# A change to a kernel

A Trainium2 kernel in Tile. Each change is traced through the code before it is run; then its result is given, and at the end why.

## The inputs

From the reference program:

~~~python
D_MODEL = 1024
BATCH = 1
SEQ = 512
DEPTH = 1
N_POOL_GROUPS = 4
POOL_GROUP_DIM = 128
POOL_WIDTH = N_POOL_GROUPS * POOL_GROUP_DIM
POOL_WINDOWS = (2, 4, 8, 16)
ATT_HEADS = 4
ATT_QK_DIM = 64
ATT_V_DIM = 2 * ATT_QK_DIM
ATT_QK_WIDTH = ATT_HEADS * 2 * ATT_QK_DIM
ATT_WIDTH = ATT_HEADS * ATT_V_DIM
Q_BLOCK = 128
REC_HEADS = 4
REC_K_DIM = 128
REC_V_DIM = 128
REC_K_WIDTH = REC_HEADS * REC_K_DIM
REC_WIDTH = REC_HEADS * REC_V_DIM
REC_CHUNK = 64
N_BRANCHES = 3
FFN_HIDDEN = ((math.ceil(8 * D_MODEL / 3) + 255) // 256) * 256
NORM_EPS = 1e-6
IN_SIZES = (
    POOL_WIDTH,
    ATT_QK_WIDTH, ATT_QK_WIDTH, ATT_WIDTH,
    REC_K_WIDTH, REC_K_WIDTH, REC_K_WIDTH,
    REC_WIDTH, REC_WIDTH,
    N_BRANCHES * D_MODEL,
)
IN_COLS = (POOL_WIDTH + 2 * ATT_QK_WIDTH + ATT_WIDTH + 3 * REC_K_WIDTH
           + 2 * REC_WIDTH + N_BRANCHES * D_MODEL)
kernel_name = "hybrid_pool_diffattn_hgrn2_encoder"
_drawn_inputs = setup_inputs
def setup_inputs(seed: int = 0) -> dict:
    key = jax.random.key(seed)
    ks = jax.random.split(key, 21)
    f32 = jnp.float32
    nrm = lambda k, shape: jax.random.normal(k, shape, f32)
    return {
        "x": nrm(ks[0], (BATCH, SEQ, D_MODEL)),
        "norm1_g": 1.0 + 0.02 * nrm(ks[1], (DEPTH, D_MODEL)),
        "w_in": nrm(ks[2], (DEPTH, D_MODEL, IN_COLS)) * D_MODEL ** -0.5,
        "pool_w": nrm(ks[3], (DEPTH, N_POOL_GROUPS, POOL_GROUP_DIM, POOL_GROUP_DIM)) * POOL_GROUP_DIM ** -0.5,
        "pool_scale": 1.0 + 0.1 * nrm(ks[4], (DEPTH, POOL_WIDTH)),
        "lam_q1": 0.1 * nrm(ks[5], (DEPTH, ATT_QK_DIM)),
        "lam_k1": 0.1 * nrm(ks[6], (DEPTH, ATT_QK_DIM)),
        "lam_q2": 0.1 * nrm(ks[7], (DEPTH, ATT_QK_DIM)),
        "lam_k2": 0.1 * nrm(ks[8], (DEPTH, ATT_QK_DIM)),
        "diff_norm_g": 1.0 + 0.02 * nrm(ks[9], (DEPTH, ATT_V_DIM)),
        "hgrn_lb": 0.5 * nrm(ks[10], (2, DEPTH, REC_K_WIDTH)),
        "hgrn_norm_g": 1.0 + 0.02 * nrm(ks[11], (DEPTH, REC_V_DIM)),
        "w_up_pool": nrm(ks[12], (DEPTH, POOL_WIDTH, D_MODEL)) * POOL_WIDTH ** -0.5,
        "w_up_attn": nrm(ks[13], (DEPTH, ATT_WIDTH, D_MODEL)) * ATT_WIDTH ** -0.5,
        "w_up_rec": nrm(ks[14], (DEPTH, REC_WIDTH, D_MODEL)) * REC_WIDTH ** -0.5,
        "w_out": nrm(ks[15], (DEPTH, D_MODEL, D_MODEL)) * D_MODEL ** -0.5,
        "norm2_g": 1.0 + 0.02 * nrm(ks[16], (DEPTH, D_MODEL)),
        "w_ffn_in": nrm(ks[17], (DEPTH, D_MODEL, 2 * FFN_HIDDEN)) * D_MODEL ** -0.5,
        "w_ffn_out": nrm(ks[18], (DEPTH, FFN_HIDDEN, D_MODEL)) * FFN_HIDDEN ** -0.5,
        "final_norm_g": 1.0 + 0.02 * nrm(ks[19], (D_MODEL,)),
    }
def setup_inputs(seed=0):
    import zlib
    import numpy as np
    out = dict(_drawn_inputs(seed))
    spreads = {}
    factors = {'lam_q1': 64.0,
     'lam_k2': 3.634,
     'diff_norm_g': 6.507,
     'hgrn_norm_g': 22.987,
     'norm2_g': 4.542,
     'final_norm_g': 8.061,
     'pool_scale': 3.42}
    for name, (base, spread) in spreads.items():
        noise = np.random.default_rng([zlib.crc32(name.encode()), seed]).standard_normal(out[name].shape)
        drawn = base * np.exp(spread * noise) if base else spread * noise
        out[name] = __import__('jax').numpy.asarray(drawn.astype(out[name].dtype))
    for name, factor in factors.items():
        out[name] = (out[name] * factor).astype(out[name].dtype)
    return out
~~~

## The kernel

This version passes the check below. Parts that the changes do not touch are left out, as marked.

~~~python
from contextlib import ExitStack, contextmanager
from itertools import islice
import numpy as np
import concourse.bass as bass
import concourse.tile as tile
from concourse import mybir
from concourse.masks import make_identity
from concourse._compat import with_exitstack
F32 = mybir.dt.float32
F32R = mybir.dt.float32r
U8 = mybir.dt.uint8
AF = mybir.ActivationFunctionType
ALU = mybir.AluOpType
PSUM = bass.MemoryType.PSUM
P = 128
S = 512
D = 1024
NB = S // P
KT = D // P
# ... lines 20 to 27 left out
def strided(t, offset, dims):
    return bass.AP(tensor=t.tensor, offset=t.offset + offset, ap=[list(t.ap[0])] + [list(d) for d in dims])
# ... lines 30 to 65 left out
def encoder_kernel(ctx: ExitStack, tc: tile.TileContext, x, norm1_g, w_in, pool_w, pool_scale,
# ... lines 67 to 74 left out
    def mm(out_, lhsT, rhs, start, stop, chain=False):
# ... lines 76 to 80 left out
        pipe.t += max(0.107, n * 0.0004167 + 0.002) if rhs.dtype == F32R else max(0.216, n * 0.001667 + 0.004)
    def transpose(out_, in_, idn):
        tc.keep_in_program_order(nc.tensor.transpose(out_, in_, idn))
        pipe.t += 0.108
    def pad(where, nbytes, name):
        where.tile([P, nbytes // 4], F32, name=name, bufs=1)
    pad(ctx.enter_context(pool("top", side="right")), 192, "top")
    const = ctx.enter_context(pool("const"))
    wraw = ctx.enter_context(pool("wraw", 2))
    wsp = ctx.enter_context(pool("wsp", 3))
    small = ctx.enter_context(pool("small", 5))
    psum = ctx.enter_context(pool("psum", 3, space=PSUM))
    def bank(name, shape=(P, 512)):
        return psum.tile(list(shape), F32, name=name, bufs=2 if name == "tp" else 3)
    x2d = x[0]
    xblk = x2d.rearrange("(b p) d -> b p d", p=P)
    warm = const.tile([P, 1], F32, name="warm")
    nc.vector.memset(warm, 0.0)
    warmed = nc.scalar.activation(out=warm, in_=warm, func=AF.Exp).ins
    ident = const.tile([P, P], F32, name="ident")
    make_identity(nc, ident)
    fixed = const.tile([P, 2], F32, name="fixed")
    onesD, minus1 = fixed[:, 0:1], fixed[:, 1:2]
    nc.vector.memset(onesD, 1.0 / P)
    nc.vector.memset(minus1, -1.0)
    mhalf = const.tile([P, 8], F32, name="mhalf")
    nc.vector.memset(mhalf, -0.5)
    masks = const.tile([P, len(LEVELS), P], U8, name="masks")
    vcol = const.tile([P, 14], F32, name="vcol")
    gain_a = const.tile([P, 1], F32, name="gain_a")
    lb = const.tile([P, 8], F32, name="lb")
    om = const.tile([P, 8], F32, name="om")
    nlam = const.tile([P, 1], F32, name="nlam")
    pscale = vcol[:, 0:4]
    gain_r = vcol[:, 13:14]
    def pow_mhalf(dst, src):
        return nc.gpsimd.tensor_tensor(out=dst, in0=src, in1=mhalf[:, :src.shape[1]], op=ALU.pow).ins
    def rsqrt_eps(dst, mean):
        ms = small.tile([P, 8], F32, name="ms")[:, :mean.shape[1]]
        eng = nc.vector if mean.space == PSUM else nc.gpsimd
        eng.tensor_scalar(out=ms, in0=mean, scalar1=1.0, scalar2=EPS, op0=ALU.mult, op1=ALU.add)
        return pow_mhalf(dst, ms)
    LAST, FF = {}, {}
    class Chunk:
        def __init__(self, src, a, b, where=None):
            self.src, self.a, self.b, self.raw, self.left, self.where = src, a, b, None, 0, where
        def ready(self):
            return self.where is None or self.where in LAST
        def load(self):
            self.raw = (LAST[self.where] if self.where else wraw).tile([P, self.a, self.b], F32, name="raw")
            return nc.sync.dma_start(out=self.raw, in_=self.src).ins
    class Part:
        def __init__(self, chunk, view, a, b, wpool=None, skip=0):
            self.chunk, self.view, self.a, self.b, self.wpool, self.skip = chunk, view, a, b, wpool, skip
            chunk.left += 1
        def ready(self):
            return True
        def split(self):
            self.hi, self.lo = split_w(self.view(self.chunk.raw), self.a, self.b, self.wpool, self.skip)
            self.chunk.left -= 1
    def split_w(view, a, b, wpool=None, skip=0):
# ... lines 142 to 148 stand in the diff
        def __init__(self):
            self.jobs, self.chunks, self.parts = [], [], []
            self.i = self.c = self.p = 0
            self.held = 0
            self.loaded = None
        limit = 3
        def add(self, parts, body):
            self.jobs.append((parts, body))
            for p in parts:
                if p not in self.parts:
                    self.parts.append(p)
                if p.chunk not in self.chunks:
                    self.chunks.append(p.chunk)
        def pump(self, need=()):
            while True:
                live = [c for c in self.chunks[:self.c] if c.left and not c.where]
                if self.c < len(self.chunks) and len(live) < 2 and self.chunks[self.c].ready():
                    with tc.issue_after(self.loaded) if self.loaded else ExitStack():
                        self.loaded = self.chunks[self.c].load()
                    self.c += 1
                    continue
                if self.p < len(self.parts):
                    p = self.parts[self.p]
                    if p.ready() and p.chunk.raw is not None and (p in need or p.wpool or self.held < self.limit):
                        p.split()
                        self.held += 0 if p.wpool else 1
                        self.p += 1
                        continue
                return
        def stream(self, n):
            for parts, body in islice(self.jobs, self.i, self.i + n):
                self.i += 1
                self.pump(parts)
                yield from body(*parts)
                later = [p for ps, _ in self.jobs[self.i:self.i + 1] for p in ps]
                self.held -= sum(1 for p in parts if p not in later and not p.wpool)
                self.pump()
    jobs = Jobs()
    class PairChunk:
        def __init__(self, src1, src2):
            self.srcs, self.raw, self.left = (src1, src2), None, 0
            self.where = None
        def ready(self):
            return self.where is None or self.where in LAST
        def load(self):
            self.raw = (LAST[self.where] if self.where else wraw).tile([P, 2, KT, P], F32, name="raw")
            self.sums = None
            for c, src in enumerate(self.srcs):
                last = nc.sync.dma_start(out=self.raw[:, c], in_=src).ins
            return last
        def add(self, where=None, after=((), ())):
            half = KT // 2 * P
            sums = self.sums = (LAST["ws"].tile([P, 4, half], F32, name="sums", bufs=1)
                                if where is None else FF["hid0"][:, where:where + 4, :])
            w11, w12 = strided(self.raw, 0, [[1, half]]), strided(self.raw, half, [[1, half]])
            with behind(after[0]):
                nc.vector.tensor_tensor(out=strided(sums, 0, [[2 * half, 2], [1, half]]),
                                        in0=strided(self.raw, 0, [[3 * half, 2], [1, half]]),
                                        in1=strided(self.raw, 2 * half, [[0, 2], [1, half]]), op=ALU.add)
            with behind(after[1]):
# ... lines 209 to 211 left out
    def behind(after):
        with ExitStack() as st:
            for i in after:
                st.enter_context(tc.issue_after(i))
            yield
    class PairPart:
# ... lines 218 to 221 left out
        def ready(self):
            after = self.chunk.after[self.which]
            return (after is None or after in FF) and (self.which in (0, 3) or "ws" in LAST)
        def split(self):
            y1 = FF.get("y1", ()) if self.which == 1 else ()
            with behind(FF.get(self.chunk.after[self.which], ()) + y1):
                self.sums_and_split()
        def sums_and_split(self):
            k = KT // 2
            if self.which in (1, 2):
                if self.chunk.sums is None:
                    self.chunk.add()
                view = self.chunk.sums[:, 2:4] if self.which == 1 else self.chunk.sums[:, 0:2]
                hi = LAST["ws"].tile([P, 2, k * P], F32R, name="shi")
                nc.scalar.copy(out=hi, in_=view)
                lo = LAST["ws"].tile([P, 2, k * P], F32R, name="slo")
                on_dve = nc.vector.tensor_tensor(out=lo, in0=view, in1=hi.bitcast(F32), op=ALU.subtract).ins
                FF.setdefault(f"s12_{self.chunk.name}", (on_dve,))
# ... lines 240 to 247 left out
    def pair_parts(name, src1, src2, after=(None,) * 4, skip=0):
        ch = PairChunk(src1, src2)
        ch.name = name
        ch.after = after
        return [PairPart(ch, i, skip) for i in range(4)]
    def product(ps, part, n, r, start):
        terms = [(part.hi, r[0]), (part.hi, r[1]), (part.lo, r[0])]
        for i, (w, m) in enumerate(terms):
            for k in range(KT // 2):
                mm(ps, w[:, n, k, :], m[:, k, :], start and i == 0 and k == 0,
# ... lines 258 to 260 left out
    class Forms:
        def __init__(self, hT):
            h, t = KT // 2, S // 2
            blocks = {n: tuple(x[:, a * h:a * h + h, b * t:b * t + t] for x in hT)
                      for n, a, b in (("r11", 0, 0), ("r12", 0, 1), ("r21", 1, 0), ("r22", 1, 1))}
            self.__dict__.update(blocks)
        def make(self, pool_, full, v):
# ... lines 268 to 276 left out
            def dve(form, **kw):
                with tc.issue_after(last[0]) if last[0] else ExitStack():
                    last[0] = form(**kw).ins
            def done(i):
                on_act = nc.scalar.copy(out=hi[:, i], in_=v[i]).ins
                setattr(self, order[i], (hi[:, i], lo[:, i]))
                dve(tt, out=lo[:, i], in0=v[i], in1=hi[:, i].bitcast(F32), op=ALU.subtract)
                return on_act, last[0]
            tt, stt = nc.vector.tensor_tensor, nc.vector.scalar_tensor_tensor
            for c in (slice(0, P), slice(P, t)):
                r11, r12, r22, v0, v1, v2 = (x[:, :, c] for x in (f["r11"], f["r12"], f["r22"], *v[:3]))
                dve(tt, out=v0, in0=r22, in1=r12, op=ALU.subtract)
                last[0] = LAST["hT_lo"] if c.start == 0 else last[0]
# ... lines 290 to 296 left out
    class SplitForms(Forms):
        def stream(self, pool_, work):
# ... lines 299 to 308 left out
            def parts(i, n, v):
                nc.scalar.copy(out=hi[:, i], in_=v)
# ... lines 311 to 323 left out
            yield step
            stt(out=n2, in0=d, scalar=-1.0, in1=n2, op0=ALU.mult, op1=ALU.subtract)
            yield step
            parts(1, "n2", n2)
            yield step
            n4 = total("r21")
            yield step
            parts(0, "d", d)
            yield step
            stt(out=n4, in0=n2, scalar=-1.0, in1=n4, op0=ALU.mult, op1=ALU.subtract)
            yield step
            parts(3, "n4", n4)
    def col_parts(w, nk, c0, ncols, step=None):
        v = w.rearrange("(kt p) c -> p kt c", p=P)
        step = step or 2048 // nk
        per = 1024 // nk
        for c in range(c0, c0 + ncols, step):
            n = min(step, c0 + ncols - c)
            ch = Chunk(v[:, :, c:c + n], nk, n)
            for j in range(0, n, per):
                yield Part(ch, lambda raw, j=j: raw[:, :, j:j + per], nk, per)
    def row_parts(w, kt0, nk, c0, wpool=None):
        v = w.rearrange("(kt p) c -> p kt c", p=P)
        for k in range(kt0, kt0 + nk, 4):
            n = min(4, kt0 + nk - k)
            ch = Chunk(v[:, k:k + n, c0:c0 + 512], n, 512)
            for j in range(0, n, 2):
                yield Part(ch, lambda raw, j=j: raw[:, j:j + 2, :], 2, 512, wpool)
    def quarter_parts(w, c0, n, where=None, skip=0):
        v = w.rearrange("(kt p) c -> p kt c", p=P)
        for c in range(0, n, 256):
            ch = Chunk(v[:, :, c0 + c:c0 + c + 256], KT, 256, where if c else None)
            yield slice(c, c + 256), [Part(ch, lambda raw, j=j: raw[:, j:j + 4, :], 4, 256, None, skip)
                                       for j in (0, 4)]
    def cols_mm(ps, part, r, nk, sub=0, lo_col=0, n=512, r_lo_last=False):
        c = slice(lo_col, lo_col + n)
        ws = slice(sub * P, sub * P + P)
        terms = [(part.hi, r[0]), (part.hi, r[1]), (part.lo, r[0])]
        if r_lo_last:
            terms[1:] = terms[:0:-1]
        for i, (w, m) in enumerate(terms):
            for k in range(nk):
                mm(ps[:, c], w[:, k, ws], m[:, k, c], i == 0 and k == 0, i == 2 and k == nk - 1)
                if k % 2:
                    yield
    def rows_mm(ps, a, bs, parts, per, ks=range(KT)):
        terms = [(a[0], "hi"), (a[1], "hi"), (a[0], "lo")]
        for i, (l, j) in enumerate(terms):
            for k in ks:
                mm(ps, l[:, k, bs], getattr(parts[k // per], j)[:, k % per, :],
                   i == 0 and k == 0, i == 2 and k == KT - 1)
                if k % 2:
                    yield
    def norm_rows(src, g_b, work, after=None):
        sq = work.tile([P, D], F32, name="hrow")
        ss = small.tile([P, 1], F32, name="ss")
        with tc.issue_after(after) if after is not None else ExitStack():
            on_act = nc.scalar.activation(out=sq, in_=src, func=AF.Square, scale=D ** -0.5, accum_out=ss).ins
        rstd = small.tile([P, 1], F32, name="rstd")
        rsqrt_eps(rstd, ss)
# ... lines 384 to 390 stand in the diff
        hi, lo = hT
        pt = bank(where, (P, 4, P))
        for j in range(4):
            c = half * 4 + j
            transpose(pt[:, j, :], h[:, c * P:(c + 1) * P], ident)
        ks = slice(half * 4, half * 4 + 4)
        bs = slice(b * P, (b + 1) * P)
        on_act = nc.scalar.copy(out=hi[:, ks, bs], in_=pt).ins
        if full is not None:
            nc.scalar.copy(out=full[:, ks, bs], in_=pt)
        with tc.issue_after(after) if after is not None else ExitStack():
            LAST["hT_lo"] = nc.vector.tensor_tensor(out=lo[:, ks, bs], in0=pt, in1=hi[:, ks, bs].bitcast(F32),
                                                    op=ALU.subtract).ins
        LAST["hT_hi"] = on_act
        return on_act
    stA = ExitStack()
    hTp = stA.enter_context(pool("hTp"))
    gp = stA.enter_context(pool("gp", 4))
    GATE = {}
    stY = ExitStack()
    def y_arena(stack, name):
        return stack.enter_context(pool(name, side="right")).tile([P, 4160], F32R, name="y_arena")
    def y_views(arena):
        return tuple(arena[:, i * 2048:i * 2048 + 2048].rearrange("p (h t) -> p h t", h=4) for i in range(2))
    yr = y_arena(stY, "yr")
    hT = (hTp.tile([P, KT, S], F32R, name="hT_hi"), hTp.tile([P, KT, S], F32R, name="hT_lo"))
    w_in2 = w_in[0]
    w_cols = w_in2.rearrange("(kt p) c -> p kt c", p=P)
    st0 = ExitStack()
    xp = st0.enter_context(pool("xp", 4))
    xw = st0.enter_context(pool("xw", 3))
    xg = st0.enter_context(pool("xg"))
    xraw = st0.enter_context(pool("xraw", 3))
    g_b = xg.tile([P, D], F32, name="g1b")
    vecs = xg.tile([14, P], F32, name="vecs")
    g_rows = xg.tile([KT, P], F32, name="g1r")
    with tc.issue_after(warmed):
        nc.scalar.dma_start(out=g_rows, in_=norm1_g.rearrange("o (k p) -> (o k) p", p=P))
    xt, first_raw = [], []
    held = None
    for b in range(NB):
        t = xp.tile([P, D], F32, name="xin")
        if b == 2:
            nc.gpsimd.tensor_copy(out=t[:, 0:1], in_=xt[0][:, 0:1])
        with tc.issue_after(held) if held is not None else ExitStack():
            held = nc.sync.dma_start(out=t, in_=xblk[b]).ins
        xt.append(t)
        if b >= 1:
            c = OFF[("rq", "rf", "rb")[b - 1]]
            t = xraw.tile([P, KT, P], F32, name="raw0")
            with tc.issue_after(held):
                held = nc.sync.dma_start(out=t, in_=w_cols[:, :, c:c + P]).ins
            first_raw.append(t)
    nc.sync.dma_start(out=vecs[0:4, :], in_=pool_scale.rearrange("o (g p) -> (o g) p", p=P))
    nc.sync.dma_start(out=vecs[4:12, :], in_=hgrn_lb.rearrange("d o (h p) -> (d o h) p", p=P))
    nc.sync.dma_start(out=vecs[12:13, :], in_=diff_norm_g)
    nc.sync.dma_start(out=vecs[13:14, :], in_=hgrn_norm_g)
    lam4 = xg.tile([P, 4, 64], F32, name="lam4")
    for i, l in enumerate((lam_q1, lam_k1, lam_q2, lam_k2)):
        nc.sync.dma_start(out=lam4[:, i, :], in_=l.broadcast_to([P, 64]))
    maskf = xg.tile([P, len(LEVELS), P], F32, name="maskf")
    nc.sync.dma_start(out=maskf, in_=c_masks)
    def busy(n):
        ps = bank("mm")
        for _ in range(n):
            mm(ps[:, 0:P], ident, ident, True, True)
# ... lines 457 to 471 stand in the diff
    for _ in range(11):
        mm(ps[:, 0:256], probe[:, 32:32 + P], probe[:, 0:256], True, True)
    class First:
        wpool = None
    first = []
    def first_split(after, lo_after=None):
        f = First()
# ... lines 479 to 496 stand in the diff
        transpose(vt[:, 0:14], vecs, ident[0:14, 0:14])
        nc.vector.tensor_copy(out=vcol, in_=vt[:, 0:14])
        nc.vector.tensor_scalar(out=gain_a, in0=vcol[:, 12:13], scalar1=1.0 - (0.8 - 0.6), scalar2=None, op0=ALU.mult)
        raw_lb = vcol[:, 4:12]
        sm = xg.tile([P, 8], F32, name="sm")
        rs = xg.tile([P, 8], F32, name="rs")
        nc.vector.tensor_tensor(out=sm, in0=raw_lb, in1=raw_lb, op=ALU.subtract)
        nc.scalar.activation(out=sm, in_=sm, func=AF.Exp)
        nc.vector.reciprocal(out=rs, in_=sm)
        nc.vector.tensor_tensor(out=sm, in0=sm, in1=rs, op=ALU.mult)
        nc.vector.tensor_tensor(out=lb, in0=sm, in1=sm, op=ALU.subtract)
        nc.vector.tensor_scalar(out=om, in0=lb, scalar1=-1.0, scalar2=1.0, op0=ALU.mult, op1=ALU.add)
        lsum = xg.tile([P, 2], F32, name="lsum")
        ltmp = xg.tile([P, 64], F32, name="ltmp")
        for i in range(2):
            nc.vector.tensor_tensor_reduce(out=ltmp, in0=lam4[:, 2 * i, :], in1=lam4[:, 2 * i + 1, :], scale=1.0,
                                           scalar=0.0, op0=ALU.mult, op1=ALU.add, accum_out=lsum[:, i:i + 1])
        nc.scalar.activation(out=lsum, in_=lsum, func=AF.Exp)
        nc.vector.tensor_tensor(out=nlam, in0=lsum[:, 1:2], in1=lsum[:, 0:1], op=ALU.subtract)
        nc.vector.tensor_scalar(out=nlam, in0=nlam, scalar1=0.8 - 0.6, scalar2=None, op0=ALU.subtract)
# ... lines 517 to 526 stand in the diff
    st0.close()
    def head_norm(o_ps, tmp, gain, r0=None, bufs=2, slack=0.0):
        og = tmp.tile([P, S], F32, name="og", bufs=bufs)
        sq = tmp.tile([P, S], F32, name="sqo", bufs=bufs)
        nc.scalar.activation(out=sq, in_=o_ps, func=AF.Square)
        nc.scalar.activation(out=og, in_=o_ps, func=AF.Copy, scale=gain)
        yield ("w", 1.3, slack)
        sp = bank("tp")
        for b in range(NB):
            mm(sp[:, b:b + 1], sq[:, b * P:(b + 1) * P], onesD, True, True)
        r = small.tile([P, NB], F32, name="rso")
        if r0 is None:
            rsqrt_eps(r, sp[:, 0:NB])
        else:
            m = small.tile([P, NB], F32, name="mo")
            nc.vector.tensor_tensor(out=m, in0=sp[:, 0:NB], in1=r0, op=ALU.mult)
            nc.vector.tensor_tensor(out=m, in0=m, in1=r0, op=ALU.mult)
            nc.vector.tensor_scalar(out=m, in0=m, scalar1=EPS, scalar2=None, op0=ALU.add)
            pow_mhalf(r, m)
            nc.vector.tensor_tensor(out=r, in0=r, in1=r0, op=ALU.mult)
        yield ("w", 3.55, slack)
        rb = bank("tp")
        for b in range(NB):
            transpose(rb[:, b * P:(b + 1) * P], r[:, b:b + 1].to_broadcast([P, P]), ident)
        return og, rb
    def new_y(yp):
        return yp.tile([P, 4, S], F32R, name="y_hi"), yp.tile([P, 4, S], F32R, name="y_lo")
    class Merged:
        def __init__(self):
            self.halves = []
        def grow(self, pool_):
            self.halves.append(pool_.tile([P, 4, S], F32, name="merged"))
        def __getitem__(self, at):
            p, k, c = at
            return self.halves[k // 4][p, k % 4, c]
    merged = Merged()
    gate_sb = {}
    PAD = 8
    def gate_tile():
        return gp.tile([P, S + 2 * PAD], F32, name="gate")
    def gate_job(idx, dt, extra=None, after=None):
        def body(part):
            if after:
                yield ("e", after, 0.0)
            ps = bank("mm")
            yield from cols_mm(ps, part, hT, KT)
            sg = GATE[extra].tile([P, S], F32, name="gate2") if extra else gate_tile()[:, 0:S]
            nc.scalar.activation(out=sg, in_=ps, func=AF.Sigmoid)
            gate_sb[idx, dt] = sg
        return body
    def gate_pair_bodies(idx, dt):
        c = {}
        def sigmoid(out_, in_, scale=1.0):
            nc.scalar.activation(out=out_, in_=in_, func=AF.Sigmoid, scale=scale)
        def first(part):
            f = LAST["gforms"]
            c["x"], c["zy"] = bank("mm")[:, 0:256], bank("rc")
            c["a"], c["b"] = (gate_tile()[:, 0:S] for _ in range(2))
            gate_sb[idx, dt], gate_sb[idx, dt + 1] = c["a"], c["b"]
            yield from product(c["x"], part, 0, f.r11, True)
            nc.scalar.copy(out=c["a"][:, 0:256], in_=c["x"])
            yield from product(c["zy"][:, 0:256], part, 1, f.r21, True)
        def second(part):
            f = LAST["gforms"]
            c["y"] = c["zy"][:, 256:]
            yield from product(c["x"], part, 1, f.n2, False)
            nc.scalar.copy(out=c["a"][:, 256:], in_=c["x"])
            yield from product(c["y"], part, 0, f.n1, True)
            FF["y1"] = (nc.scalar.copy(out=c["b"][:, 256:], in_=c["y"]).ins,)
        def third(part):
            f = LAST["gforms"]
# ... lines 598 to 601 left out
        def fourth(part):
            sigmoid(c["b"][:, 256:], c["b"][:, 256:], -1.0)
            sigmoid(c["a"], c["a"])
            yield from product(c["x"], part, 0, LAST["gforms"].n4, False)
            sigmoid(c["b"][:, 0:256], c["x"], -1.0)
        return first, second, third, fourth
    def up_job(idx, dt, y, first, last_hl):
        def body(part):
            ps = bank("mm")
            yield from cols_mm(ps, part, y(), 4, dt % 2)
            if part.skip and dt % 2:
                mm(bank("tp"), part.lo[:, 3, P:2 * P], y()[0][:, 3, :], True, True)
# ... lines 614 to 620 left out
            if last_hl:
                hi, lo = last_hl()
                nc.scalar.copy(out=hi[:, dt, :], in_=total)
# ... lines 624 to 626 left out
    class Branch:
# ... lines 628 to 631 left out
        def add_gates(self, dts, extra=None, after=None):
            for dt in dts:
                jobs.add([next(self.gates)], gate_job(self.idx, dt, extra, after))
# ... lines 635 to 671 left out
    def first_front_job():
        front_tiles(0)
        for i in range(3):
            yield from cols_mm(ps0[i], first[i], hT, KT, 0, 256, 256)
            front_evac(0, i, ps0[i])
        mark("F0")
    def front_job(h, i):
        def body(part):
# ... lines 680 to 683 left out
            ps = bank("mm")
            yield from cols_mm(ps, part, hT, KT)
# ... lines 686 to 689 left out
    def values_job(cs, evac, last):
        def body(*parts):
            for b in range(NB):
                ps = bank("mm")[:, 0:256]
                yield from rows_mm(ps, hT, slice(b * P, (b + 1) * P), parts, 4)
                evac(b, cs, ps)
# ... lines 696 to 698 left out
    def v_rec_evac(b, cs, ps):
        nc.scalar.copy(out=v_rec[:, b, cs], in_=ps)
    def rec_gate_job(h):
        def body(part):
            ps = bank("mm")
            yield from cols_mm(ps, part, hT, KT)
# ... lines 705 to 710 left out
    def rec_scan(h):
# ... lines 712 to 722 left out
        def key_copy(n):
            kc = rh.tile([P, S], F32, name="kc", bufs=3)
            nc.scalar.copy(out=strided(kc, 0, [[2 * n, S // (2 * n)], [n, 2], [1, n]]),
# ... lines 726 to 730 left out
        ps = bank("rc", (P, NB, P))
        for b in range(NB):
            bs = slice(b * P, (b + 1) * P)
            mm(ps[:, b, :], kd[:, bs], q[:, bs], True, True)
        nc.scalar.copy(out=pt, in_=ps)
# ... lines 736 to 738 left out
        while n < P:
            nb2 = S // (2 * n)
            ps = bank("rc", (P, NB, P))
            for b in range(NB):
                ks = kc[:, b * P:(b + 1) * P]
                qs = strided(kq, b * P, [[2 * n, P // (2 * n)], [S + n, 2], [1, n]])
                mm(ps[:, b, :], ks, qs, True, True)
# ... lines 746 to 767 left out
        for d in range(2):
            ps = bank(("rc", "tp")[d], (P, NB, P))
            for j in range(3):
                b = j + d
                transpose(ps[:, j, :], kq[:, 2 + d, b * P:(b + 1) * P], ident)
            nc.scalar.copy(out=kT[:, 3 * d:3 * d + 3, :], in_=ps[:, 0:3, :])
# ... lines 774 to 778 left out
        for d in range(2):
            ps = bank(("rc", "tp")[d], (P, NB, P))
            order = (0, 1, 2) if d == 0 else (2, 1, 0)
            for j in order:
                mm(ps[:, j, :], kT[:, 3 * d + j, :], vs[j + d], True, True)
            for prev, j in zip((None,) + order, order):
                own = st[:, 3 * d + j, :]
                if prev is None:
                    nc.scalar.copy(out=own, in_=ps[:, j, :])
# ... lines 788 to 792 left out
        ps = bank("rc")
        for b in range(NB):
            o = ps[:, b * P:(b + 1) * P]
            mm(o, vs[b], pt[:, b, :], True, False)
            for d in range(2):
                if 0 <= b - 1 + 2 * d < NB:
                    j = b - 1 if d == 0 else b
                    mm(o, st[:, 3 * d + j, :], kq[:, 1 - d, b * P:(b + 1) * P], False, b == (0 if d else 3) or d == 1)
# ... lines 801 to 805 left out
        nc.scalar.copy(out=y_rec[0][:, h, :], in_=og)
# ... lines 807 to 809 left out
    vparts = list(quarter_parts(w_in2, OFF["ri"], 512, None, 192))
# ... lines 811 to 816 left out
    jobs.jobs.append((first, lambda *_: first_front_job()))
# ... lines 818 to 820 left out
    for i, (cs, parts) in enumerate(vparts):
        jobs.add(parts, values_job(cs, v_rec_evac, "V" if i else None))
# ... lines 823 to 830 left out
    def first_query_job(part):
        ATT["aq0"] = bank("mm")
        yield from cols_mm(ATT["aq0"], part, hT, KT)
    jobs.add([next(cols["aq"])], first_query_job)
    n_rec = len(jobs.jobs)
    def att_front_job(h, what):
        top, bot = slice(0, 64), slice(64, 128)
        def body(part=None):
# ... lines 839 to 845 left out
            else:
                ps = bank("mm")
                yield from cols_mm(ps, part, hT, KT)
# ... lines 849 to 854 left out
            for n, l, own, other in (("k0", "l0", top, bot), ("k1", "l1", bot, top)):
                nc.scalar.copy(out=t[n][own, :], in_=ps[own, :])
                nc.scalar.copy(out=t[n][other, :], in_=ps[own, :])
                nc.vector.tensor_tensor(out=t[l][own, :], in0=ps[own, :], in1=t[n][own, :].bitcast(F32),
                                        op=ALU.subtract)
                nc.scalar.copy(out=t[l][other, :], in_=t[l][own, :].bitcast(F32))
            mark(f"AF{h}")
        return body
    def v_att_evac(b, cs, ps):
        vh, vl = ATT["v"]
        nc.scalar.copy(out=vh[:, b, cs], in_=ps)
        nc.vector.tensor_tensor(out=vl[:, b, cs], in0=ps, in1=vh[:, b, cs].bitcast(F32), op=ALU.subtract)
    def att_head(h):
# ... lines 868 to 877 left out
        def scores(i):
# ... lines 879 to 881 left out
            for c in range(2):
                ps = bank("rc")
                mm(ps, t[f"q{c}"][:, bs], t[f"k{c}"], True, False)
                mm(ps, t[f"q{c}"][:, bs], t[f"l{c}"], False, True)
# ... lines 886 to 890 left out
                ex.append(s)
# ... lines 892 to 898 left out
        def turn(i):
            bs = slice(i * P, (i + 1) * P)
            p = probs.pop(i)
            pt = bank("tp", (P, NB, P))
            for k in range(NB):
                transpose(pt[:, k, :], p[:, k * P:(k + 1) * P], ident)
            nc.scalar.copy(out=aT[0][:, :, bs], in_=pt)
# ... lines 906 to 921 left out
        ps = bank("rc")
        es = slice(h * P, (h + 1) * P)
        terms = [(vh, aT[0]), (vl, aT[0]), (vh, aT[1])]
        for i, (a, r) in enumerate(terms):
            for k in range(NB):
                mm(ps, a[:, k, es], r[:, k, :], i == 0 and k == 0, i == 2 and k == NB - 1)
# ... lines 928 to 932 left out
        nc.scalar.copy(out=y_attn[0][:, h, :], in_=og)
# ... lines 934 to 940 left out
    aparts = list(quarter_parts(w_in2, OFF["av"], 512, None, 192))
    for i, (cs, parts) in enumerate(aparts):
        jobs.add(parts, values_job(cs, v_att_evac, "VA" if i else None))
# ... lines 944 to 946 left out
    POOL = {}
    def pool_job(g):
        def body(part):
            ps = bank("mm")
            yield from cols_mm(ps, part, hT, KT)
# ... lines 952 to 954 left out
            nc.scalar.copy(out=u[:, PAD:PAD + S], in_=ps)
# ... lines 956 to 965 left out
    def pool_windows():
        stt = nc.vector.scalar_tensor_tensor
        for g, win in enumerate(WINDOWS):
# ... lines 969 to 983 left out
            stt(out=ends, in0=ends, scalar=float(win), in1=POOL["rc"][:, g], op0=ALU.mult, op1=ALU.mult)
# ... lines 985 to 988 left out
    def pool_mix():
        w, whi, wlo = POOL["w"], POOL["whi"], POOL["wlo"]
        nc.scalar.copy(out=whi, in_=w)
        nc.vector.tensor_tensor(out=wlo, in0=w, in1=whi.bitcast(F32), op=ALU.subtract)
        for g in range(4):
# ... lines 994 to 996 left out
            nc.scalar.copy(out=hi, in_=d)
            nc.vector.tensor_tensor(out=lo, in0=d, in1=hi.bitcast(F32), op=ALU.subtract)
            yield ("w", 2.6)
            ps = bank("rc")
            for i, (w_, r) in enumerate(((whi, hi), (whi, lo), (wlo, hi))):
                mm(ps, w_[:, g, :], r, i == 0, i == 2)
# ... lines 1003 to 1014 left out
    br_att = Branch(1, lambda: ATT["y"], w_up_attn, last_hl=lambda: LAST["m"])
# ... lines 1016 to 1024 left out
    OUT = {}
    def out_quarter_job(cs, first):
        def body(*parts):
            m, x2 = LAST["m"], LAST["x2"]
            pss = {}
            for b in range(3 if first else 0):
                pss[b] = bank("mm")[:, 0:256]
                yield from rows_mm(pss[b], m, slice(b * P, (b + 1) * P), parts, 4, range(KT - 2))
            for b in range(NB):
                ps = pss.get(b)
                if ps is None:
                    ps = bank("mm")[:, 0:256]
                yield from rows_mm(ps, m, slice(b * P, (b + 1) * P), parts, 4, range(KT - 2 if b in pss else 0, KT))
                nc.vector.tensor_tensor(out=x2[:, b, cs], in0=x2[:, b, cs], in1=ps, op=ALU.add)
        return body
    def out_last_job():
        def body(*parts):
            done = []
            for b in range(NB):
                ps = bank("mm")
                yield from rows_mm(ps, LAST["m"], slice(b * P, (b + 1) * P), parts, 2)
                x2 = LAST["x2"]
                nc.vector.tensor_tensor(out=x2[:, b, 512:], in0=x2[:, b, 512:], in1=ps, op=ALU.add)
                if b == 0:
                    wlo = (LAST["wlo"],)
                    pairs[1][1].chunk.add(4, (wlo, wlo))
                OUT[b], rows, _ = norm_rows(x2[:, b, :], OUT["g"], OUT["w"])
                mark(f"N{b}")
                if b < 2:
                    done.append((rows,))
# ... lines 1055 to 1057 left out
    def norm2_stream():
        for b in range(NB):
            yield ("e", f"N{b}", 4.2)
            h = OUT.pop(b)
            rows_T(h, OUT["hT"], b, 0, full=OUT["full"])
            rows_T(h, OUT["hT"], b, 1, full=OUT["full"])
            mark(f"H{b}")
    for cs, parts in quarter_parts(w_out[0], 0, 512, "wx"):
        jobs.add(parts, out_quarter_job(cs, cs.start == 0))
    class Late:
        def tile(self, *a, **k):
            return LAST["wp"].tile(*a, **k)
    out_parts = list(row_parts(w_out[0], 0, KT, 512, Late()))
# ... lines 1071 to 1081 left out
    def ffn_start_job(p1, u0, g0):
        yield ("e", "H1", 1.3)
        yield from pair_bodies[1][0](p1)
        FF["first"] = [bank("mm"), bank("rc")]
        yield from cols_mm(FF["first"][0], g0, OUT["hT"], KT, 0, 0, 256)
        yield ("e", "H3", 1.3)
        yield from cols_mm(FF["first"][0], g0, OUT["hT"], KT, 0, 256, 256, True)
        yield from cols_mm(FF["first"][1], u0, OUT["hT"], KT)
# ... lines 1090 to 1101 left out
    def unread(part):
        w = part.hi.rearrange("p n k c -> p (n k c)")
        for skip in (0, 16):
            mm(bank("tp"), w[:, 0:P], w[:, skip:skip + 512], True, True)
    def ffn_pair_bodies(j):
        c = {}
        def first(part):
            f = FF["forms"]
            c["x"], c["zy"] = bank("mm")[:, 0:256], bank("rc")
            c["u"] = FF["u"].tile([P, S], F32, name="u")
            yield from product(c["x"], part, 0, f.r11, True)
            nc.scalar.copy(out=c["u"][:, 0:256], in_=c["x"])
# ... lines 1114 to 1116 left out
        def second(part):
# ... lines 1118 to 1123 left out
            for n, _ in enumerate(product(c["x"], part, 1, f.n2, False)):
# ... lines 1125 to 1127 left out
            nc.scalar.copy(out=c["u"][:, 256:], in_=c["x"])
            yield from product(y, part, 0, f.n1, True)
            FF["y1"] = (nc.scalar.copy(out=c["g"], in_=y).ins,)
        def third(part):
# ... lines 1132 to 1134 left out
            on_dve = nc.vector.tensor_tensor(out=c["g"], in0=c["x"], in1=c["g"], op=ALU.add).ins
            if j == 1:
                FF["g1"] = (on_dve,)
# ... lines 1138 to 1150 left out
    after = {1: (None, None, "forms_mid", "forms_mid"), 2: ("g1",) * 4, 3: ("s12_2",) * 4}
    pairs = {j: pair_parts(j, *ffn_cols(j), after.get(j, (None,) * 4)) for j in range(1, FT)}
# ... lines 1153 to 1166 left out
    def hid_split(i):
        if i in hid_parts or i > LAST_JOB:
            return
        hi, lo = (LAST["ws"].tile([P, 2, S], F32R, name=n) for n in ("shi", "slo"))
        j = PLAIN[i][0]
        view = FF["hid"][j // 8][:, hid_slot(j):hid_slot(j) + 2, :]
        nc.scalar.copy(out=hi, in_=view)
        nc.vector.tensor_tensor(out=lo, in0=view, in1=hi.bitcast(F32), op=ALU.subtract)
        hid_parts[i] = hi, lo
    def out_cols(b, c0, w):
        return LAST["x2"][:, b, c0:c0 + w]
# ... lines 1178 to 1180 left out
    def out_sums(b, c0, w, col, out_=None):
# ... lines 1182 to 1184 left out
        sq = nc.scalar.activation(out=junk[:, 0:w], in_=x, func=AF.Square, scale=D ** -0.5,
                                  accum_out=FF["stats"][:, col:col + 1]).ins
# ... lines 1187 to 1191 left out
    def out_rstd(b, n):
        st = [FF["stats"][:, 4 * b + i:4 * b + i + 1] for i in range(n)]
        ms = small.tile([P, 1], F32, name="ss2")
        if n == 2:
            on_dve = nc.vector.tensor_tensor(out=ms, in0=st[0], in1=st[1], op=ALU.add).ins
        else:
            on_dve = nc.vector.scalar_tensor_tensor(out=ms, in0=st[1], scalar=st[0], in1=st[2],
                                                    op0=ALU.add, op1=ALU.add).ins
        rstd = small.tile([P, 1], F32, name="rstd")
        pow_mhalf(rstd, ms)
        return rstd, on_dve
    def out_store(b, rstd, src=None):
        a, c = out_cols(b, 512, 512), out_cols(b, 0, 512)
        nc.scalar.activation(out=a, in_=a, func=AF.Copy, scale=rstd)
        nc.scalar.dma_start(out=outb[b][:, 512:], in_=a)
        nc.vector.tensor_scalar(out=c, in0=c if src is None else src, scalar1=rstd, scalar2=None, op0=ALU.mult)
# ... lines 1208 to 1210 left out
    def sv_load(name, k, h):
# ... lines 1212 to 1214 left out
        with tc.issue_after(jobs.loaded):
            jobs.loaded = nc.sync.dma_start(out=SV["A"][name], in_=wo[:, k:k + NS, h * 512:h * 512 + 512]).ins
# ... lines 1217 to 1224 left out
    for j in (B_LOW, B_HIGH):
        b_rows.append(Rows(wo[:, j:j + 2, :], 2, D))
        b_rows[-1].row, b_rows[-1].left = j, 1
    def sv_left(g, n):
        v, nt = SV[g][n], NT[g]
        if g == "B":
            hi, lo = (wsp.tile([P, 1088], F32R, name=m)[:, 0:512].rearrange("p (a b) -> p a b", a=nt)
                      for m in ("whi", "wlo"))
            nc.scalar.copy(out=hi, in_=v)
# ... lines 1234 to 1236 left out
    def sv_right(g, n):
        v = SV[g][n]
        if g == "B":
            hi, lo = (LAST["ws"].tile([P, 2, S], F32R, name=m) for m in ("shi", "slo"))
            nc.scalar.copy(out=hi, in_=v)
            nc.vector.tensor_tensor(out=lo, in0=v, in1=hi.bitcast(F32), op=ALU.subtract)
            return hi, lo
        t = OUT["hT"][0 if n in ("r11", "n1", "r22", "n4") else 1]
        for ks in (slice(0, 2), slice(2, 4)):
            hi, lo = t[:, 0:4, :][:, ks, :], t[:, 4:8, :][:, ks, :]
            nc.scalar.copy(out=hi, in_=v[:, ks, :])
# ... lines 1248 to 1270 left out
    def sv_d_n1(g):
        v = SV[g]
        v["d"] = LAST["ws"].tile([P, NS, 512], F32, name="sums", bufs=1) if g == "A" else FF["hid"][2][:, 6:8, :]
# ... lines 1274 to 1310 left out
    def plain_job(i):
        def body(*parts):
            if i == 0:
                names = ("mm", "rc", "mm", "rc", "tp", "tp", "mm", "rc")
                FF["acc"] = {o: bank(n) for o, n in zip(ORDER, names)}
# ... lines 1316 to 1318 left out
            for n, (b, h) in enumerate(ORDER):
                acc, bs = FF["acc"][b, h], slice(b * P, (b + 1) * P)
                for kk in range(2):
                    for m, (a, j) in enumerate([(0, "hi"), (1, "hi"), (0, "lo")]):
                        mm(acc, t[a][:, kk, bs], getattr(parts[h], j)[:, kk, :], (i, kk, m) == (0, 0, 0),
# ... lines 1324 to 1330 left out
    def sv_product(ps, n, i, start, stop, cols=slice(0, 512)):
        bs = slice(i * P, (i + 1) * P)
        terms = [(g, a, j) for g in ("A", "B") for a, j in ((0, 0), (1, 0), (0, 1))]
        for m, (g, a, j) in enumerate(terms):
            for k in range(NT[g]):
                mm(ps, LEFT[n, g][a][:, k, bs], RIGHT[n, g][j][:, k, cols], start and (m, k) == (0, 0),
                   stop and m == len(terms) - 1 and k == NT[g] - 1, True)
    def seven_job():
        acc = FF["acc"]
        x = [bank("mm"), bank("rc")]
        y = [bank("mm"), bank("rc")]
# ... lines 1342 to 1405 left out
        late, _ = out_rstd(2, 2)
        yield
        own = bank("tp")
        src = FF["u"].tile([P, S], F32, name="u")
# ... lines 1410 to 1413 left out
        with behind((out_sums(3, 0, 256, 1, src[:, first]),)):
# ... lines 1415 to 1417 left out
        out_sums(3, 256, 256, 2, src[:, second])
        out_store(3, out_rstd(3, 3)[0], src)
        yield
    for i, (j, _) in enumerate(PLAIN):
# ... lines 1422 to 1424 left out
    jobs.jobs.append(((), seven_job))
# ... lines 1426 to 1429 left out
    with ExitStack() as st:
# ... lines 1431 to 1435 left out
        POOL["rc"] = st.enter_context(pool("prc")).tile([P, 4, 2, 8], F32, name="rcnt")
        rc = c_rcnt.rearrange("o g t -> o (g t)").broadcast_to([P, 4 * S]).rearrange("p (g t) -> p g t", g=4)
        for i in range(2):
            nc.sync.dma_start(out=POOL["rc"][:, :, i, :], in_=rc[:, :, i * (S - 8):i * (S - 8) + 8])
# ... lines 1440 to 1448 left out
    LAST["gforms"] = SplitForms(hT)
    fm = stG.enter_context(pool("gforms"))
    with ExitStack() as st:
# ... lines 1452 to 1455 left out
        POOL["whi"], POOL["wlo"] = (pp.tile([P, 4, P], F32R, name=n) for n in ("pwhi", "pwlo"))
        nc.sync.dma_start(out=POOL["w"], in_=pool_w[0].rearrange("g c d -> c g d"))
        forms = LAST["gforms"].stream(fm, st.enter_context(pool("gwork", 3)))
        pipe.run([pool_mix(), forms, jobs.stream(n_forms - n_att)])
    pad(fm, 64, "ws_a")
    LAST["ws"] = stG.enter_context(pool("gws", 2))
    LAST["m"] = tuple(t[:, 16:4112].rearrange("p (k t) -> p k t", k=KT) for t in (yp, yr))
    pipe.run([jobs.stream(n_gates - n_forms)])
    stG.close()
    del LAST["ws"]
    pad(stM.enter_context(pool("m_a", side="right")), 192, "m_a")
    LAST["wp"] = stM.enter_context(pool("wop", 4, side="right"))
    LAST["wx"] = stA.enter_context(pool("wx"))
    pipe.run([jobs.stream(n_last - n_gates)])
    stA.close()
    LAST["x2"] = ctx.enter_context(pool("x2p")).tile([P, NB, D], F32, name="x2")
    nc.sync.dma_start(out=LAST["x2"], in_=x2d.rearrange("(b p) d -> p b d", p=P))
    h2p = ctx.enter_context(pool("h2p"))
    pad(h2p, 192, "h2_a")
    OUT["hT"] = (h2p.tile([P, KT, S], F32R, name="h2_hi"), h2p.tile([P, KT, S], F32R, name="h2_lo"))
# ... lines 1476 to 1482 left out
    with ExitStack() as st:
# ... lines 1484 to 1486 left out
        FF["forms"] = Forms(OUT["hT"])
# ... lines 1488 to 1492 left out
    LAST["ws"] = ctx.enter_context(pool("wss", 2))
# ... lines 1494 to 1508 left out
def _shape_constants():
# ... lines 1510 to 1516 left out
    rc = []
    for w in WINDOWS:
        lo = np.clip(t - w // 2, 0, S - 1)
        hi = np.clip(t + w // 2 - 1, 0, S - 1)
        rc.append(1.0 / (hi - lo + 1))
    return {"c_masks": masks.astype(np.float32), "c_dist": dist.astype(np.float32),
            "c_rcnt": np.stack(rc)[None].astype(np.float32)}
def kernel(**inputs):
# ... lines 1525 to 1533 left out
    for name, a in given.items():
        arrays[f"in_{name}_dram"] = a
        args.append(nc.dram_tensor(f"in_{name}_dram", a.shape, _mybir.dt.from_np(a.dtype), kind="ExternalInput").ap())
    for i, (shape, dtype) in enumerate(_OUTS):
        dt = _mybir.dt.from_np(_np.dtype(dtype))
        args.append(nc.dram_tensor(f"out_{i}_dram", shape, dt, kind="ExternalOutput").ap())
# ... lines 1540 to 1544 left out
~~~

## The check

Each version is built for the chip and then run in the instruction-level simulator with its race detector on. The run must end, and the outputs must be finite and agree with the reference within bounds. A version can fail by a data race, a semaphore race, a deadlock, NaN or inf, wrong values, a read of memory that it has not written, or a refusal by the build. The simulator fills memory that was never written with NaN and refuses most reads of bytes that still belong to an earlier tile. Tile gives a tile its slot at its first write; tiles of one tag take their slots in the order in which the code first writes them, while other ready work may be reordered; a deadlock over slots is found when the kernel is built.

## Change 1, to the kernel above

~~~diff
--- before.py
+++ after.py
@@ -142,7 +142,7 @@
         n, k = a * b, skip // 4
         hi, lo = ((wpool or wsp).tile([P, n if wpool else 1088], F32R, name=name)[:, k:k + n]
                   .rearrange("p (a b) -> p a b", a=a) for name in ("whi", "wlo"))
-        nc.scalar.copy(out=hi, in_=view)
+        LAST["whi"] = nc.scalar.copy(out=hi, in_=view).ins
         LAST["wlo"] = nc.vector.tensor_tensor(out=lo, in0=view, in1=hi.bitcast(F32), op=ALU.subtract).ins
         return hi, lo
     class Jobs:
@@ -384,7 +384,8 @@
         h = work.tile([P, D], F32, name="hrow")
         for half in range(2):
             cs = slice(half * 512, half * 512 + 512)
-            on_dve = nc.vector.scalar_tensor_tensor(out=h[:, cs], in0=src[:, cs], scalar=rstd, in1=g_b[:, cs],
+            g = g_b[half] if isinstance(g_b, list) else g_b[:, cs]
+            on_dve = nc.vector.scalar_tensor_tensor(out=h[:, cs], in0=src[:, cs], scalar=rstd, in1=g,
                                                     op0=ALU.mult, op1=ALU.mult).ins
         return h, on_dve, on_act
     def rows_T(h, hT, b, half, after=None, where="tp", full=None):
@@ -457,15 +458,20 @@
     busy(6)
     gt = bank("tp")
     transpose(gt[:, 0:KT], g_rows, ident[0:KT, 0:KT])
-    busy(1)
+    ps = bank("mm")
+    for _ in range(2):
+        transpose(ps[:, 0:P], ident, ident)
     g_cols = xg.tile([P, KT], F32, name="g1c")
     nc.vector.tensor_copy(out=g_cols, in_=gt[:, 0:KT])
+    g_ps = []
     for half in range(2):
         gt = bank("rc", (P, 4, P))
         for j in range(4):
             transpose(gt[:, j, :], g_cols[:, half * 4 + j:half * 4 + j + 1].to_broadcast([P, P]), ident)
-        (nc.scalar.copy if half else nc.vector.tensor_copy)(
-            out=g_b[:, half * 512:half * 512 + 512], in_=gt.rearrange("p a b -> p (a b)"))
+        g_ps.append(gt.rearrange("p a b -> p (a b)"))
+    def gain_copy(half, after):
+        with tc.issue_after(after):
+            return nc.scalar.copy(out=g_b[:, half * 512:half * 512 + 512], in_=g_ps[half]).ins
     probe = xg.tile([P, 1024], F32R, name="probe")
     nc.scalar.copy(out=probe, in_=ident.rearrange("p (o c) -> p o c", o=1).to_broadcast([P, 8, P]))
     ps = bank("mm")
@@ -479,18 +485,21 @@
         with behind((after,) if lo_after is None else (after, lo_after)):
             f.hi, f.lo = split_w(first_raw[len(first)], KT, P, None, 64)
         first.append(f)
-    h01 = [norm_rows(xt[b], g_b, xw) for b in range(2)]
+    h01 = [norm_rows(xt[b], g_ps, xw) for b in range(2)]
+    gain_copy(0, h01[1][2])
     on_act = []
     for b in range(2):
-        where = ("tp", "rc")[b]
+        where = (("tp", "tp"), ("rc", "mm"))[b]
         after = h01[1][1] if b == 0 else LAST["wlo"]
-        rows_T(h01[b][0], hT, b, 0, after, where)
-        on_act.append(rows_T(h01[b][0], hT, b, 1, after, where))
+        rows_T(h01[b][0], hT, b, 0, after, where[0])
+        on_act.append(rows_T(h01[b][0], hT, b, 1, after, where[1]))
         if b == 0:
             first_split(h01[1][2], LAST["hT_lo"])
-    h23 = [norm_rows(xt[b], g_b, xw, on_act[1])[0] for b in range(2, 4)]
     first_split(on_act[1])
-    first_split(on_act[1])
+    h23 = [norm_rows(xt[2], g_b, xw, LAST["whi"])]
+    h23.append(norm_rows(xt[3], g_b, xw, gain_copy(1, h23[0][2])))
+    first_split(h23[1][2], h23[1][1])
+    h23 = [h[0] for h in h23]
     jobs.held = 3
     def small_vectors():
         vt = bank("tp")
@@ -517,10 +526,10 @@
     ps0 = [bank("mm") for _ in range(3)]
     for i in range(3):
         for n, _ in enumerate(cols_mm(ps0[i], first[i], hT, KT, 0, 0, 256, i == 0)):
-            if (i, n) in ((1, 5), (2, 5)):
+            if (i, n) in ((1, 11), (2, 3)):
                 b = 1 + i
-                rows_T(h23[b - 2], hT, b, 0)
-                rows_T(h23[b - 2], hT, b, 1)
+                rows_T(h23[b - 2], hT, b, 0, None, ("tp", "rc")[b - 2])
+                rows_T(h23[b - 2], hT, b, 1, None, ("tp", "rc")[b - 2])
     with tc.issue_after(LAST["hT_lo"]):
         small_vectors()
         nc.vector.tensor_copy(out=masks, in_=maskf)
~~~

### Trace

1. The diff, hunk by hunk.
 - `split_w`: the ScalarE copy to `hi` is recorded as `LAST["whi"]`. No buffer changes.
 - `norm_rows`: the gain operand becomes `g_b[half]` for a list, else `g_b[:, cs]`, with `cs` = 0:512 or 512:1024.
 - Gain set-up: `busy(1)` becomes two transposes into an `mm` bank. The two gain broadcasts stay in two `rc` banks, kept in `g_ps`. The copies to `g_b` move into `gain_copy(half, after)`.
 - First two rows: `norm_rows(xt[b], g_ps, xw)`, then `gain_copy(0, ...)`. The `rows_T` banks become `tp`,`tp` and `rc`,`mm`.
 - Last two rows: `norm_rows` for `xt[2]` and `xt[3]` use `g_b`, with `gain_copy(1, ...)` called between them. The three splits are reordered.
 - First products: `rows_T` for blocks 2 and 3 moves to `(1, 11)` and `(2, 3)`, in tags `tp` and `rc`.

2. `LAST["whi"] = nc.scalar.copy(out=hi, in_=view).ins`. The first printed reader is `norm_rows(xt[2], g_b, xw, LAST["whi"])`. Before it, `first_split(h01[1][2], LAST["hT_lo"])` runs at b == 0, and then `first_split(on_act[1])` runs. Both reach `split_w`, so the name exists and holds the second split's ScalarE copy. The Square it precedes is also on ScalarE, so the added edge ties two instructions of one queue, earlier to later. Closed.

3. Is a PSUM gain operand legal in `scalar_tensor_tensor`? For b = 0 and 1, in0 is `src[:, cs]` in SBUF, `rstd` is an SBUF [P, 1] scalar, and in1 is `g_ps[half]` in PSUM, shape [P, 512] fp32, one full bank. The Trainium skill's PSUM page allows a VectorE instruction at most one tensor input from PSUM, and pointer scalars do not count. There is exactly one here. The output `h` is in SBUF. Legal.

4. Banks of the set-up. The tags give `mm` 3, `rc` 3 and `tp` 2, which is 8 banks of 2 KiB. `busy(6)` takes the first `mm`, the new `ps` the second and the probe `ps` the third. The two new transposes write `ps[:, 0:P]` from `ident` and nothing reads that tile, so its release depends only on those PE writes. `g_ps` occupies two `rc` banks. The third `rc` goes to `rows_T` of b = 1, half 0, and the next `mm` to half 1, once an earlier warm-up tile releases. Neither wait depends on `gain_copy(1)`.

5. Does holding `g_ps[1]` close a cycle? Its last reader is `gain_copy(1, h23[0][2])`, behind the Square of `xt[2]`. That Square follows the second `whi`, which follows `on_act[1]`, the ScalarE copy of block 1. Block 1's transposes use the third `rc` and an `mm` bank, so they need nothing from `gain_copy(1)`. The next `rc` request is `rows_T` for block 3, much later. No cycle.

6. The `hrow` slots, 3 buffers. First writes come in the order sq0, h0, sq1, h1, sq2, h2, sq3, h3. h1 takes the slot of sq0, already consumed. sq2 likely takes sq1's slot and h2 that of h0, read by its transposes; sq3 takes h1's slot, read by its transposes, and h3 takes sq2's slot. All those transposes are written before `h23`. They close without waiting on `h23`.

7. Who writes `g_b` before it is read? The tile is `g_b = xg.tile([P, D], F32, name="g1b")`. The old code wrote both halves in the loop, before any `norm_rows`. That write is removed: the loop now only does `g_ps.append(...)`. The remaining printed writer before the `with` body of `small_vectors` is `gain_copy`, which writes `g_b[:, half * 512:half * 512 + 512]`.
 The calls in code order are:
 - `gain_copy(0, h01[1][2])`: writes columns 0:512.
 - `h23 = [norm_rows(xt[2], g_b, xw, LAST["whi"])]`: half 0 reads `g_b[:, 0:512]`, written. Half 1 reads `g_b[:, 512:1024]`.
 - `h23.append(norm_rows(xt[3], g_b, xw, gain_copy(1, h23[0][2])))`: the argument is evaluated first, so columns 512:1024 are written here, before the `xt[3]` norm but after the `xt[2]` norm was traced.
 `g_b` is a tile and not a list, so `isinstance(g_b, list)` is false and the `g_b[:, cs]` arm is the one taken for `xt[2]`. Its half-1 read of 2 KiB per partition precedes the only write of those bytes.

8. Could scheduling put the write first? Tile derives the dependency from the order of tracing: the VectorE read comes first and the ScalarE write second, so the edge is write-after-read and `gain_copy(1)` waits for the read. The explicit edge of `gain_copy(1)` is to the Square of `xt[2]`, not a reason for the read to wait. So the read always comes first. It is ordered, hence not a race, and nothing waits backwards, hence not a deadlock. The slot of `g_b` exists from `gain_copy(0)`, so the tile itself is placed.
 The bytes are never written at that point: between `xg.tile` and here no DMA names `g_b`, and the norm gain goes to `g_rows`. The simulator holds NaN there, or another tile's leftover if the region was used before.

9. Remaining places. `cols_mm` with nk = 8 yields 3 × 4 = 12 times, n = 0..11, so `(1, 11)` and `(2, 3)` are both hit, with b = 2 and b = 3. These products use columns 0:256, blocks 0 and 1 only, so later `rows_T` of blocks 2 and 3 is in time for the 256:512 pass. `first_split(h23[1][2], h23[1][1])` gives a ScalarE and a VectorE edge, both to earlier instructions. `h23 = [h[0] for h in h23]` restores the tiles that `h23[b - 2]` expects.

10. Weighing. The bank, slot and queue changes close. The one fault is the `xt[2]` norm reading `g_b[:, 512:1024]` before `gain_copy(1)`; it is met on every schedule. Its consequence would be NaN in block 2 of `hT`, but the read itself comes before any such value can spread. The forecast is a failure by a read of memory that was never written, with NaN as the next most likely label.

Verdict before the run: it reads memory that it has not written, or goes out of bounds (chance of passing: 3 in 100).

### Result

The version read memory that it had not written, or went out of bounds.

~~~text
RuntimeError: Attempt to read data for sbuf tensor g1b_117 (id: 19) accessed memory that's uninitialized
~~~

## Trying a fix

Step 7 found this fault: `g1b_117` in the message is the tile `g_b`, read at columns 512:1024 by the `xt[2]` norm. The repair supplies that half from `g_ps[1]`, already written, which keeps `gain_copy(1, ...)` behind the Square of `xt[2]` as the change intended.

~~~diff
--- before.py
+++ after.py
@@ -497,5 +497,5 @@
             first_split(h01[1][2], LAST["hT_lo"])
     first_split(on_act[1])
-    h23 = [norm_rows(xt[2], g_b, xw, LAST["whi"])]
+    h23 = [norm_rows(xt[2], [g_b[:, 0:512], g_ps[1]], xw, LAST["whi"])]
     h23.append(norm_rows(xt[3], g_b, xw, gain_copy(1, h23[0][2])))
     first_split(h23[1][2], h23[1][1])
~~~

The list takes the `g_b[half]` arm: half 0 reads columns written by `gain_copy(0, ...)`, half 1 reads the transposed bank, with one PSUM tensor input. `xt[3]` still reads `g_b` after both copies. The bank of `g_ps[1]` gains a VectorE reader, which needs only the `xt[2]` statistics and the `hrow` slot of h0; block 3 asks for `rc` later, so no slot cycle appears. The remaining risk is a second fault further on, hidden by the early stop. Chance of passing: 90 in 100.

The patched version passed the check.

The pass confirms that both gain halves of the `xt[2]` norm are now written before they are read, and that the added read of `g_ps[1]` closes no slot cycle. It was not run on a chip. The patch cures the fault and gives up no part of the change: `gain_copy(1, h23[0][2])` keeps its place behind the Square of `xt[2]`. The change's other hunks passed together with it, so none is proven alone.

## Why change 1 failed

The rule comes from the stated check: most reads of a tile's bytes may not come before something has written them in that tile. Tile orders a read and a write of the same bytes as the code traces them, so a write traced later cannot serve an earlier read. Before the change, the set-up loop filled both halves of `g_b` ahead of every norm.

A chip would be harmed too: by the code it would scale half of block 2 by whatever the SBUF held (not run).

The trace in hindsight. The forecast was right. Step 7 decided it, because it followed the evaluation of arguments: the write comes "before the `xt[3]` norm but after the `xt[2]` norm was traced". Of the two contents that step 8 left open, the message settles on bytes that were never written. The patched version keeps the PSUM gain operand, the bank tags and the moved `rows_T` calls of steps 3, 4 and 9, so its pass supports them under this check. Step 6's exact `hrow` slot assignment remains inferred from the tags and the buffer count. Step 1 is inexact where it says that the three splits are reordered: they keep their order among themselves. The second moves ahead of the `h23` norms, and the third stays after them with new edges; the fault does not turn on this.

To carry over. When a change postpones the copy that fills part of a shared tile, list the tile's readers in tracing order and check that each column range is written before its first reader, including calls hidden in another call's arguments.
